# Fixed issue order for the end of the down projection: residual, norm, transposes and the next block's modulated input

A Trainium2 kernel in Tile, reviewed for correctness before it was run.

## The reference

~~~python
import jax
import jax.numpy as jnp
from jax import lax
import numpy as np
D_MODEL = 1024
BATCH = 1
SEQ = 256
DEPTH = 2
GRID_W = 64
CTX_LEN = 256
N_MOD = 9
D_FF = 2816
GLA_HEADS = 4
GLA_DK = 64
GLA_DV = 128
GLA_GATE_RANK = 16
GLA_TAU = 16.0
GLA_CHUNK = 64
FOURIER_GROUPS = 4
FOURIER_CH = 128
MLA_HEADS = 8
MLA_NOPE = 64
MLA_ROPE = 32
MLA_V = 64
MLA_Q_RANK = 384
MLA_KV_RANK = 256
ROPE_BASE = 10000.0
Q_BLOCK = 128
N_BRANCH = 3
BRANCH_W = 512
EPS = 1e-6
IN_SPLIT = (
    ('gla_q', GLA_HEADS * GLA_DK),
    ('gla_k', GLA_HEADS * GLA_DK),
    ('gla_v', GLA_HEADS * GLA_DV),
    ('gla_g', GLA_HEADS * GLA_DV),
    ('gla_a_f', GLA_GATE_RANK),
    ('gla_a_b', GLA_GATE_RANK),
    ('fourier', FOURIER_GROUPS * FOURIER_CH),
    ('mla_cq', MLA_Q_RANK),
    ('mla_ckv', MLA_KV_RANK),
    ('mla_kr', MLA_ROPE),
    ('gates', N_BRANCH * D_MODEL),
)
D_IN = sum(s for _, s in IN_SPLIT)
kernel_name = 'hybrid_gla_fnet_mla_macaron'
def _rmsnorm(x, g):
    xf = x.astype(jnp.float32)
    y = xf * lax.rsqrt(jnp.mean(xf * xf, axis=-1, keepdims=True) + EPS)
    return (y * g.astype(jnp.float32)).astype(x.dtype)
def _modulation(cond, w, b):
    m = jax.nn.silu(cond) @ w + b
    return jnp.split(m[:, None, :], N_MOD, axis=-1)
def _half_ffn(x, mod, g_pre, g_post, wg, wu, wd):
    shift, scale, gate = mod
    h = _rmsnorm(x, g_pre) * (1 + scale) + shift
    y = (jax.nn.silu(h @ wg) * (h @ wu)) @ wd
    return x + 0.5 * gate * _rmsnorm(y, g_post)
def _split_in(z):
    out = {}
    off = 0
    for name, size in IN_SPLIT:
        out[name] = z[..., off:off + size]
        off += size
    return out
def _axial_rope_tables(n):
    ROWS = n // GRID_W
    rows = jnp.repeat(jnp.arange(ROWS, dtype=jnp.float32), GRID_W)
    cols = jnp.tile(jnp.arange(GRID_W, dtype=jnp.float32), ROWS)
    half = MLA_ROPE // 2
    inv_freq = ROPE_BASE ** (-jnp.arange(0, half, 2, dtype=jnp.float32) / half)
    ang_r = rows[:, None] * inv_freq
    ang_c = cols[:, None] * inv_freq
    return (jnp.cos(ang_r)[:, None], jnp.sin(ang_r)[:, None], jnp.cos(ang_c)[:, None], jnp.sin(ang_c)[:, None])
def _rotate(x, cos, sin):
    h = x.shape[-1] // 2
    x1, x2 = x[..., :h], x[..., h:]
    return jnp.concatenate([x1 * cos - x2 * sin, x2 * cos + x1 * sin], axis=-1)
def _rope2d(x, tabs):
    cr, sr, cc, sc = tabs
    xf = x.astype(jnp.float32)
    a = MLA_ROPE // 2
    out = jnp.concatenate([_rotate(xf[..., :a], cr, sr), _rotate(xf[..., a:], cc, sc)], axis=-1)
    return out.astype(x.dtype)
def _gla_chunked(q, k, v, log_a, s0):
    b, n, h, dk = q.shape
    dv = v.shape[-1]
    nc = n // GLA_CHUNK
    def chunks(t):
        return t.astype(jnp.float32).reshape(b, nc, GLA_CHUNK, h, t.shape[-1]).transpose(1, 0, 3, 2, 4)
    tril = jnp.tril(jnp.ones((GLA_CHUNK, GLA_CHUNK), bool))[:, :, None]
    def step(state, inp):
        qc, kc, vc, gc = inp
        cum = jnp.cumsum(gc, axis=2)
        rel = jnp.where(tril, cum[:, :, :, None, :] - cum[:, :, None, :, :], -jnp.inf)
        attn = jnp.einsum('bhtd,bhtsd,bhsd->bhts', qc, jnp.exp(rel), kc)
        out = jnp.einsum('bhts,bhse->bhte', attn, vc) + jnp.einsum('bhtd,bhde->bhte', qc * jnp.exp(cum), state)
        tot = cum[:, :, -1:, :]
        state = jnp.exp(tot)[:, :, 0, :, None] * state + jnp.einsum('bhsd,bhse->bhde', kc * jnp.exp(tot - cum), vc)
        return state, out
    s_fin, o = lax.scan(step, s0, (chunks(q), chunks(k), chunks(v), chunks(log_a)))
    return o.transpose(1, 0, 3, 2, 4).reshape(b, n, h, dv), s_fin
def _gla_branch(z, s0_f, s0_b, w_dec, b_dec, g_norm):
    b, n, _ = z['gla_q'].shape
    dt = z['gla_v'].dtype
    def heads(t, d):
        return t.reshape(b, n, GLA_HEADS, d)
    q = heads(z['gla_q'], GLA_DK) * GLA_DK ** -0.5
    k = heads(z['gla_k'], GLA_DK)
    v = heads(z['gla_v'], GLA_DV)
    la_f = heads(jax.nn.log_sigmoid((z['gla_a_f'] @ w_dec[0] + b_dec[0]).astype(jnp.float32)) / GLA_TAU, GLA_DK)
    la_b = heads(jax.nn.log_sigmoid((z['gla_a_b'] @ w_dec[1] + b_dec[1]).astype(jnp.float32)) / GLA_TAU, GLA_DK)
    o_f, s_f = _gla_chunked(q, k, v, la_f, s0_f)
    o_b, s_b = _gla_chunked(q[:, ::-1], k[:, ::-1], v[:, ::-1], la_b[:, ::-1], s0_b)
    o = (o_f + o_b[:, ::-1]).astype(dt)
    y = _rmsnorm(o, g_norm) * jax.nn.silu(heads(z['gla_g'], GLA_DV))
    return y.reshape(b, n, GLA_HEADS * GLA_DV), s_f, s_b
def _fourier(f):
    b, n, _ = f.shape
    g = f.astype(jnp.float32).reshape(b, n, FOURIER_GROUPS, FOURIER_CH)
    y = jnp.fft.fft2(g, axes=(1, 3), norm='ortho').real
    return y.reshape(b, n, FOURIER_GROUPS * FOURIER_CH).astype(f.dtype)
def _mla_project(z, q_norm, w_uq, kv_norm, w_ukv):
    b, n, _ = z['mla_cq'].shape
    q = (_rmsnorm(z['mla_cq'], q_norm) @ w_uq).reshape(b, n, MLA_HEADS, MLA_NOPE + MLA_ROPE)
    kv = (_rmsnorm(z['mla_ckv'], kv_norm) @ w_ukv).reshape(b, n, MLA_HEADS, MLA_NOPE + MLA_V)
    return q[..., :MLA_NOPE], q[..., MLA_NOPE:], kv[..., :MLA_NOPE], z['mla_kr'], kv[..., MLA_NOPE:]
def _mla_context_attention(qn, qr, kn, kr, v):
    scale = (MLA_NOPE + MLA_ROPE) ** -0.5
    s = jnp.einsum('bqhd,bkhd->bhqk', qn, kn) + jnp.einsum('bqhr,bkr->bhqk', qr, kr)
    p = jax.nn.softmax(s.astype(jnp.float32) * scale, axis=-1).astype(v.dtype)
    o = jnp.einsum('bhqk,bkhe->bqhe', p, v)
    return o.reshape(o.shape[0], o.shape[1], MLA_HEADS * MLA_V)
def _mla_latent_attention(qn, qr, kn, kr, v, kn_c, kr_c, v_c):
    b, n, h, _ = qn.shape
    nb = n // Q_BLOCK
    scale = (MLA_NOPE + MLA_ROPE) ** -0.5
    def blocks(t):
        return t.reshape(b, nb, Q_BLOCK, *t.shape[2:]).swapaxes(0, 1)
    def attend(blk):
        qn_i, qr_i = blk
        s_lat = jnp.einsum('bqhd,bkhd->bhqk', qn_i, kn) + jnp.einsum('bqhr,bkr->bhqk', qr_i, kr)
        s_ctx = jnp.einsum('bqhd,bkhd->bhqk', qn_i, kn_c) + jnp.einsum('bqhr,bkr->bhqk', qr_i, kr_c)
        s = jnp.concatenate([s_lat, s_ctx], axis=-1).astype(jnp.float32) * scale
        p = jax.nn.softmax(s, axis=-1).astype(v.dtype)
        return jnp.einsum('bhqk,bkhe->bqhe', p[..., :n], v) + jnp.einsum('bhqk,bkhe->bqhe', p[..., n:], v_c)
    o = lax.map(attend, (blocks(qn), blocks(qr)))
    return o.swapaxes(0, 1).reshape(b, n, h * MLA_V)
def _merge(ya, yb, yc, gates, w_branch, w_out):
    g = jax.nn.sigmoid(gates.astype(jnp.float32)).astype(ya.dtype)
    ga, gb, gc = jnp.split(g, N_BRANCH, axis=-1)
    m = ga * (ya @ w_branch[0]) + gb * (yb @ w_branch[1]) + gc * (yc @ w_branch[2])
    return m @ w_out
def _token_mixing(xl, xc, mod_l, mod_c, g_pre, g_post, w_in, w_dec, b_dec, g_gla, q_norm, w_uq, kv_norm, w_ukv, w_branch, w_out, rope, ctx_out):
    shift_l, scale_l, gate_l = mod_l
    shift_c, scale_c, gate_c = mod_c
    hl = _rmsnorm(xl, g_pre) * (1 + scale_l) + shift_l
    hc = _rmsnorm(xc, g_pre) * (1 + scale_c) + shift_c
    zl = _split_in(hl @ w_in)
    zc = _split_in(hc @ w_in)
    zero = jnp.zeros((xc.shape[0], GLA_HEADS, GLA_DK, GLA_DV), jnp.float32)
    ya_c, s_f, s_b = _gla_branch(zc, zero, zero, w_dec, b_dec, g_gla)
    ya_l, _, _ = _gla_branch(zl, s_f, s_b, w_dec, b_dec, g_gla)
    yb_l = _fourier(zl['fourier'])
    qn_c, qr_c, kn_c, kr_c, v_c = _mla_project(zc, q_norm, w_uq, kv_norm, w_ukv)
    qn_l, qr_l, kn_l, kr_l, v_l = _mla_project(zl, q_norm, w_uq, kv_norm, w_ukv)
    qr_l = _rope2d(qr_l, rope)
    kr_l = _rope2d(kr_l[:, :, None, :], rope)[:, :, 0, :]
    yc_l = _mla_latent_attention(qn_l, qr_l, kn_l, kr_l, v_l, kn_c, kr_c, v_c)
    xl = xl + gate_l * _rmsnorm(_merge(ya_l, yb_l, yc_l, zl['gates'], w_branch, w_out), g_post)
    if ctx_out:
        yb_c = _fourier(zc['fourier'])
        yc_c = _mla_context_attention(qn_c, qr_c, kn_c, kr_c, v_c)
        xc = xc + gate_c * _rmsnorm(_merge(ya_c, yb_c, yc_c, zc['gates'], w_branch, w_out), g_post)
    return xl, xc
def setup_inputs(seed: int = 0) -> dict:
    key = jax.random.key(seed)
    ks = jax.random.split(key, 21)
    L, D = DEPTH, D_MODEL
    def nrm(k, shape, scale=1.0):
        return scale * jax.random.normal(k, shape, jnp.float32)
    return {
        'x': nrm(ks[0], (BATCH, SEQ, D)),
        'c': nrm(ks[1], (BATCH, D)),
        'ctx': nrm(ks[2], (BATCH, CTX_LEN, D)),
        'c_ctx': nrm(ks[3], (D,)),
        'w_mod': nrm(ks[4], (L, D, N_MOD * D), 0.5 * D ** -0.5),
        'b_mod': nrm(ks[5], (L, N_MOD * D), 0.01),
        'norm_pre': 1.0 + nrm(ks[6], (L, 3, D), 0.02),
        'norm_post': 1.0 + nrm(ks[7], (L, 3, D), 0.02),
        'ffn_w_gate': nrm(ks[8], (L, 2, D, D_FF), D ** -0.5),
        'ffn_w_up': nrm(ks[9], (L, 2, D, D_FF), D ** -0.5),
        'ffn_w_down': nrm(ks[10], (L, 2, D_FF, D), D_FF ** -0.5),
        'w_in': nrm(ks[11], (L, D, D_IN), D ** -0.5),
        'gla_w_decay': nrm(ks[12], (L, 2, GLA_GATE_RANK, GLA_HEADS * GLA_DK), GLA_GATE_RANK ** -0.5),
        'gla_b_decay': nrm(ks[13], (L, 2, GLA_HEADS * GLA_DK), 0.01),
        'gla_norm': 1.0 + nrm(ks[14], (L, GLA_DV), 0.02),
        'mla_q_norm': 1.0 + nrm(ks[15], (L, MLA_Q_RANK), 0.02),
        'mla_w_uq': nrm(ks[16], (L, MLA_Q_RANK, MLA_HEADS * (MLA_NOPE + MLA_ROPE)), MLA_Q_RANK ** -0.5),
        'mla_kv_norm': 1.0 + nrm(ks[17], (L, MLA_KV_RANK), 0.02),
        'mla_w_ukv': nrm(ks[18], (L, MLA_KV_RANK, MLA_HEADS * (MLA_NOPE + MLA_V)), MLA_KV_RANK ** -0.5),
        'w_branch': nrm(ks[19], (L, N_BRANCH, BRANCH_W, D), BRANCH_W ** -0.5),
        'w_out': nrm(ks[20], (L, D, D), D ** -0.5),
    }
def reference(x, c, ctx, c_ctx, w_mod, b_mod, norm_pre, norm_post, ffn_w_gate, ffn_w_up, ffn_w_down, w_in, gla_w_decay, gla_b_decay, gla_norm, mla_q_norm, mla_w_uq, mla_kv_norm, mla_w_ukv, w_branch, w_out):
    rope = _axial_rope_tables(x.shape[1])
    xl, xc = x, ctx
    for layer in range(DEPTH):
        last = layer == DEPTH - 1
        mod_l = _modulation(c, w_mod[layer], b_mod[layer])
        mod_c = _modulation(c_ctx[None, :], w_mod[layer], b_mod[layer])
        ffn_a = (norm_pre[layer, 0], norm_post[layer, 0], ffn_w_gate[layer, 0], ffn_w_up[layer, 0], ffn_w_down[layer, 0])
        ffn_b = (norm_pre[layer, 2], norm_post[layer, 2], ffn_w_gate[layer, 1], ffn_w_up[layer, 1], ffn_w_down[layer, 1])
        xl = _half_ffn(xl, mod_l[0:3], *ffn_a)
        xc = _half_ffn(xc, mod_c[0:3], *ffn_a)
        xl, xc = _token_mixing(xl, xc, mod_l[3:6], mod_c[3:6], norm_pre[layer, 1], norm_post[layer, 1], w_in[layer], gla_w_decay[layer], gla_b_decay[layer], gla_norm[layer], mla_q_norm[layer], mla_w_uq[layer], mla_kv_norm[layer], mla_w_ukv[layer], w_branch[layer], w_out[layer], rope, not last)
        xl = _half_ffn(xl, mod_l[6:9], *ffn_b)
        if not last:
            xc = _half_ffn(xc, mod_c[6:9], *ffn_b)
    return xl
_drawn_inputs = setup_inputs
def setup_inputs(seed=0):
    import zlib
    import numpy as np
    out = dict(_drawn_inputs(seed))
    spreads = {}
    factors = {'b_mod': 2.719,
     'norm_pre': 3.586,
     'norm_post': 5.411,
     'gla_b_decay': 8.0,
     'gla_norm': 8.0,
     'mla_q_norm': 8.0,
     'mla_kv_norm': 8.0}
    for name, (base, spread) in spreads.items():
        noise = np.random.default_rng([zlib.crc32(name.encode()), seed]).standard_normal(out[name].shape)
        drawn = base * np.exp(spread * noise) if base else spread * noise
        out[name] = jnp.asarray(drawn.astype(out[name].dtype))
    for name, factor in factors.items():
        out[name] = (out[name] * factor).astype(out[name].dtype)
    return out
~~~

## The kernel before

This version passed the check below.

Parts that the change does not touch are left out, as marked.

~~~python
from contextlib import ExitStack
import numpy as np
import concourse.bass as bass
import concourse.tile as tile
from concourse import mybir
F32 = mybir.dt.float32
F32R = mybir.dt.float32r
U32 = mybir.dt.uint32
AF = mybir.ActivationFunctionType
ALU = mybir.AluOpType
AX = mybir.AxisListType
PSUM = bass.MemoryType.PSUM
L = 2
D = 1024
NT = 8
FM = 22
M0 = 3
EPS = 1e-6
TAU = 1.0 / 16.0
SM = 96.0 ** -0.5
UNIT = 1024
SUB = 512
RAW_BUFS = 4
FIRST_BUFS = 4
C_BUFS = 37
SUB_AHEAD = 8, 9
PER = 5
PER_ATT = 4
HOLD_D, HOLD_O = 6, 8
V_PRE, V_POST, V_BMOD, V_GLAN, V_QN, V_KVN, V_BDEC, NV = 0, 48, 96, 240, 242, 248, 252, 260
C_ID, C_ONE, C_R, C_MASK, C_MH, C_32, NC_ = 0, 128, 256, 384, 544, 548, 549
X_, K_, V_, G_, CKV_, CQ_, FO_, GA_ = 0, 1, 5, 9, 13, 15, 18, 22
ORDER = ((0, 1, 2), (1, 0, 3))
DFT = (0, 128, 256, 385, 512, 641)
N_DFT = DFT[-1]
class _Nil:
    def __getattr__(self, _):
        return self
    def __call__(self, *a, **k):
        return self
    def __getitem__(self, _):
        return self
    def __enter__(self):
        return self
    def __exit__(self, *a):
        return False
class Stream:
    def __init__(self, k, order=None):
        self.k, self.order, self.dry = k, order, order is None
        self.seen = []
        self.cur = None
        if self.dry:
            return
        self.subs = []
        self.unit_subs = []
        for u, (key, n, raw) in enumerate(order):
            ids = []
            if raw:
                ids.append(len(self.subs))
                self.subs.append((u, 0, n, True))
            else:
                h = n if n <= SUB else ((n // 128 + 1) // 2) * 128
                for o in range(0, n, h):
                    ids.append(len(self.subs))
                    self.subs.append((u, o, min(h, n - o), False))
            self.unit_subs.append(ids)
        self.dma = 0
        self.held = [], []
        self.raw_t = {}
        self.left = [len(s) for s in self.unit_subs]
        self.done_units = 0
        self.split = 0
        self.parts = {}
        self.u = -1
        self.s = -1
    def _done(self, u):
        self.left[u] -= 1
        if self.left[u] == 0:
            self.raw_t.pop(u)
    def load(self):
# ... lines 81 to 85 left out
        t = k.c([n], f"raw{self.dma}") if first else k.raw_p.tile([128, n], F32, tag="raw", name=f"raw{self.dma}")
        self.held[first].append(self.dma)
        k.nc.sync.dma_start(t, k.src(key))
        self.raw_t[self.dma] = t
        self.dma += 1
    def pump(self):
        k, nc = self.k, self.k.nc
        moved = True
        while moved:
            moved = False
            while self.dma < len(self.order):
                first = self.order[self.dma][0][0] == "wm0"
                n = FIRST_BUFS if first else RAW_BUFS
                if len(self.held[first]) >= n and self.left[self.held[first][-n]]:
                    break
                self.load()
                moved = True
            while self.split < len(self.subs):
                u, o, n, raw = self.subs[self.split]
                if raw:
# ... lines 106 to 113 left out
                nc.scalar.copy(hi, w)
                nc.vector.tensor_tensor(lo, w, hi.bitcast(F32), ALU.subtract)
                self.parts[self.split] = (hi, lo, n)
                self._done(u)
                self.split += 1
                moved = True
    def unit(self, key, n, raw=False):
        if self.dry:
            self.seen.append((key, n, raw))
# ... lines 123 to 135 left out
    def next(self, n=128):
        if self.dry:
            return _Nil(), _Nil()
        hi, lo, size = self.cur
        if hi is None or self.pos >= size:
            if self.cur[0] is not None:
                self.parts.pop(self.s)
            self.s += 1
# ... lines 144 to 150 left out
class K:
    def __init__(self, nc, tc, io, order=None):
        self.nc, self.tc, self.io = nc, tc, io
        self.dry = order is None
        self.W = Stream(self, order)
    def src(self, key):
        name, idx, a, b = key
        ap = self.io[name][idx]
        return ap if a is None else ap[:, a:b]
    def pools(self, ctx):
        P = lambda **k: ctx.enter_context(self.tc.tile_pool(**k))
# ... lines 162 to 169 left out
        self.mm_p = P(name="mm", bufs=3, space=PSUM)
        self.aux_p = P(name="aux", bufs=5, space=PSUM)
    def c(self, shape, name, dt=F32):
        return self.c_p.tile([128] + list(shape), dt, tag="c", name=name)
    def rows(self, n, name, dt=F32):
        ts = [self.c([min(2, n - j), 512], f"{name}{j}", dt) for j in range(0, n, 2)]
        return [ts[j // 2][:, j % 2, :] for j in range(n)]
    def split_rows(self, n, name):
        return [self.rows(n, name + w, F32R) for w in "hl"]
    def s(self, name, shape=(512,), dt=F32):
        return self.s_p.tile([128] + list(shape), dt, tag="s", name=name)
    def f(self, name, shape):
        return self.f_p.tile([128] + list(shape), F32, tag="f", name=name)
    def t(self, name, n=256):
        return self.t_p.tile([128, n], F32, tag="t", name=name)
    def v(self, name, n):
        return self.v_p.tile([128, n], F32, tag=f"v{n}", name=name)
    def mm(self, name):
        return self.mm_p.tile([128, 512], F32, tag="mm", name=name)
    def aux(self, name, shape=(512,)):
        return self.aux_p.tile([128] + list(shape), F32, tag="aux", name=name)
    def setup(self):
        nc, c = self.nc, self.const
        self.cond = c.tile([128, NT, 32], F32, name="cond")
        self.cst = c.tile([128, NC_], F32, name="cst")
        self.vec = c.tile([128, NV], F32, name="vec")
        self.wdec = c.tile([64, 2, 256], F32, name="wdec")
        self.x = c.tile([128, 4, D], F32, name="x")
        self.sink = c.tile([128, D], F32, name="sink")
        nc.scalar.dma_start(self.cond, self.io["cond"])
        for j in range(4):
            nc.sync.dma_start(self.x[:, j, :], self.io["x"][j])
        nc.scalar.dma_start(self.cst, self.io["cst"])
        nc.scalar.dma_start(self.vec, self.io["vec"])
        nc.scalar.activation(self.cond, self.cond, AF.Silu)
        self.ident = self.cst[:, C_ID:C_ID + 128]
        self.ones = self.cst[:, C_ONE:C_ONE + 128]
        self.modv = [[None] * 9 for _ in range(L)]
    def setup_late(self):
        nc = self.nc
        nc.scalar.dma_start(self.wdec, self.io["wdec"])
        self.gnh = self.const.tile([128, L], F32, name="gnh")
        nc.vector.tensor_scalar(self.gnh, self.vec[:, V_GLAN:V_GLAN + L], 0.5, None, ALU.mult)
        self.cond_rows()
    def cond_rows(self):
# ... lines 215 to 219 left out
        self.junk = self.c([1024], "junk")
    def mod_finish(self, l, i, m, ts=slice(0, NT)):
        nc = self.nc
        n = ts.stop - ts.start
        o = V_BMOD + (l * 9 + i) * NT
        mt = m[:, ts, :]
        vb = lambda o: self.vec[:, o + ts.start:o + ts.stop].unsqueeze(2).broadcast_to([128, n, 2])
        nc.vector.tensor_tensor(mt, mt, vb(o), ALU.add)
        which, part = divmod(i, 3)
        g = (l * 3 + which) * NT
        if part == 1:
            nc.vector.scalar_tensor_tensor(mt, mt, 1.0, vb(V_PRE + g), ALU.add, ALU.mult)
        elif part == 2:
            nc.vector.scalar_tensor_tensor(mt, mt, 1.0 if which == 1 else 0.5, vb(V_POST + g), ALU.mult, ALU.mult)
    def mod_tile(self, name):
        m = self.const.tile([128, 32], F32, name=name)
        self.nc.gpsimd.memset(m, 0.0)
        return m, m.rearrange("p (r t) -> p t r", r=2)[:, 0:NT, :]
    def mod_chunk(self, l, i):
        nc = self.nc
        whole, m = self.mod_tile(f"m{l}_{i}")
        rs = [1] if l == L - 1 and i > 4 else [0, 1]
        for t in range(NT):
            w = self.W.unit(("wmod", (l, i, t), None, None), 1024, raw=True)
            for r in rs:
                nc.vector.scalar_tensor_tensor(w if r else self.junk, w, 1.0, self.cbc[r], ALU.mult, ALU.mult,
                                               accum_out=m[:, t, r:r + 1])
            self.W.raw_done()
# ... lines 248 to 251 left out
        if i % 3 == 2:
            rows = self.dram_p.tile([32, 128], F32, tag="rows", name=f"rows{l}_{i}")
# ... lines 254 to 283 left out
    def start(self):
        nc = self.nc
        self.new_h("h00")
        mps = self.aux("mod")
        m2 = [self.mod_tile(f"m0_{a}")[1] for a in range(2)]
        self.modv[0][0:2] = m2
        ss, v, r = self.v("xs", 4), self.v("xv", 4), self.v("xr", 4)
        for j in range(4):
            xj = self.x[:, j, :]
            if j % 2:
                nc.vector.scalar_tensor_tensor(self.c([D], "xsq"), xj, 1.0 / D, xj, ALU.mult, ALU.mult, accum_out=ss[:, j:j + 1])
            else:
                nc.scalar.activation(self.sink, xj, AF.Square, scale=D ** -0.5, accum_out=ss[:, j:j + 1])
        nc.vector.tensor_scalar(v, ss, EPS, None, ALU.add)
        nc.gpsimd.tensor_tensor(r, v, self.cst[:, C_MH:C_MH + 4], ALU.pow)
        self.first_mod(0, m2, mps)
        nt = [self.c([2, 512], f"nt{u}") for u in range(4)]
        for hf in range(2):
            ns = []
            for j in (2 * hf, 2 * hf + 1):
                ns.append(self.c([D], f"n{j}"))
                if j % 2:
                    nc.vector.tensor_scalar(ns[-1], self.x[:, j, :], r[:, j:j + 1], None, ALU.mult)
                else:
                    nc.scalar.activation(ns[-1], self.x[:, j, :], AF.Copy, scale=r[:, j:j + 1])
            for u, p in enumerate(self.turned(ns)):
                (nc.scalar.copy if u % 2 else nc.vector.tensor_copy)(nt[u][:, :, 256 * hf:256 * hf + 256], p)
        pg = [self.mm("pg") for _ in range(M0)]
        pu = [self.aux("pu") for _ in range(M0)]
        for t in range(NT):
            if t:
                self.first_mod(t, m2, mps)
            for hf in range(2):
                self.pre_tile(0, 0, hf, t, nt[t // 2][:, t % 2, 256 * hf:256 * hf + 256])
            self.W.unit(("wgu0", (t,), None, None), M0 * 256)
            for m in range(M0):
                for p in (pg[m], pu[m]):
                    hi, lo = self.W.next()
                    self.acc(p, hi, lo, self.hi[t], self.lo[t], t == 0, t == NT - 1)
            if t == 3:
                self.setup_late()
        return list(zip(pg, pu))
    def rstd(self, sqs, invd, name):
        return self.rstd_of(self.sums(sqs, name), invd, name)
    def sums(self, sqs, name, n=256):
        nc = self.nc
        cps = self.aux(name + "c")
        for c in range(n // 128):
            for i, sq in enumerate(sqs):
                nc.tensor.matmul(cps[:, c:c + 1], lhsT=sq[:, 128 * c:128 * c + 128], rhs=self.ones[:, 0:1],
                                 start=i == 0, stop=i == len(sqs) - 1)
        return cps[:, 0:n // 128]
    def rstd_of(self, sums, invd, name):
        nc = self.nc
        nb = sums.shape[1] if not self.dry else 0
        v = self.v(name + "v", nb)
        nc.vector.tensor_scalar(v, sums, invd, EPS, ALU.mult, ALU.add)
        r = self.v(name + "r", nb)
        nc.gpsimd.tensor_tensor(r, v, self.cst[:, C_MH:C_MH + nb], ALU.pow)
        bc = self.aux(name + "b")
        for c in range(nb):
            nc.tensor.matmul(bc[:, 128 * c:128 * c + 128], lhsT=r[:, c:c + 1].broadcast_to([128, 128]), rhs=self.ident,
                             start=True, stop=True)
        return bc[:, 0:128 * nb]
    def new_h(self, name):
        self.hi, self.lo = self.split_rows(NT, name)
    def turned(self, ns):
        out = [self.aux("pt", (2, 256)) for _ in range(4)]
        for j, n in enumerate(ns):
            self.turn_tile(out, j, n)
        return out
    def turn_tile(self, out, j, n):
        for t in range(NT):
            self.nc.tensor.transpose(out[t // 2][:, t % 2, 128 * j:128 * j + 128], n[:, 128 * t:128 * t + 128], self.ident)
    def pre_tile(self, l, which, hf, t, n):
        nc = self.nc
        sl = slice(256 * hf, 256 * hf + 256)
        A, B = self.modv[l][3 * which + 1][:, t, hf:hf + 1], self.modv[l][3 * which][:, t, hf:hf + 1]
        tmp = self.t("pnt")
        hi, lo = self.hi[t][:, sl], self.lo[t][:, sl]
        nc.scalar.activation(hi, n, AF.Identity, bias=B, scale=A)
        nc.vector.tensor_scalar(tmp, n, A, B, ALU.mult, ALU.add)
        nc.vector.tensor_tensor(lo, tmp, hi.bitcast(F32), ALU.subtract)
    def norm_of(self, sa, sb):
        nc = self.nc
        v, r = self.v("nv", 1), self.v("nr", 1)
        nc.vector.scalar_tensor_tensor(v, sa, EPS, sb, ALU.add, ALU.add)
        nc.gpsimd.tensor_tensor(r, v, self.cst[:, C_MH:C_MH + 1], ALU.pow)
        return r
    def residual(self, j, ss, out):
        nc = self.nc
        r = self.norm_of(ss[:, 0:1], ss[:, 1:2])
        sx = self.v("sx", 2)
        for h in range(2):
            sl = slice(512 * h, 512 * h + 512)
            xj = self.x[:, j, sl]
            nc.vector.scalar_tensor_tensor(xj, self.y[j][:, sl], r, xj, ALU.mult, ALU.add)
            if out:
                nc.sync.dma_start(self.io["out"][j - 2][:, sl], xj)
            else:
                nc.scalar.activation(self.sink[:, sl], xj, AF.Square, scale=D ** -0.5, accum_out=sx[:, h:h + 1])
        if out:
            return None
        r = self.norm_of(sx[:, 0:1], sx[:, 1:2])
        n = self.c([D], f"n{j}")
        nc.vector.tensor_scalar(n, self.x[:, j, :], r, None, ALU.mult)
        return n
    def acc(self, ps, hi, lo, rhi, rlo, first, last):
        nc = self.nc
        nc.tensor.matmul(ps, lhsT=hi, rhs=rhi, start=first, stop=False)
        nc.tensor.matmul(ps, lhsT=hi, rhs=rlo, start=False, stop=False)
        nc.tensor.matmul(ps, lhsT=lo, rhs=rhi, start=False, stop=last)
    def dense(self, key, rhi, rlo, t0, name):
        ps = self.mm(name)
        nk = len(rhi)
        self.W.unit(key, nk * 128)
        for kt in range(nk):
            hi, lo = self.W.next()
            self.acc(ps[:, t0:512], hi, lo, rhi[kt][:, t0:512], rlo[kt][:, t0:512], kt == 0, kt == nk - 1)
        return ps
    def dense_pair(self, keys, t0, names):
        if t0:
            self.late()
            return [self.dense(k, self.hi, self.lo, t0, n) for k, n in zip(keys, names)]
        out, blocks = [], []
        for key, n in zip(keys, names):
            self.W.unit(key, 1024)
            blocks.append([self.W.next() for _ in range(NT)])
            out.append((self.aux if len(out) > 2 else self.mm)(n))
        for hf in range(2):
            sl = slice(256 * hf, 256 * hf + 256)
            for kt in range(NT):
                for ps, bl in zip(out, blocks):
                    hi, lo = bl[kt]
                    self.acc(ps[:, sl], hi, lo, self.hi[kt][:, sl], self.lo[kt][:, sl], kt == 0, kt == NT - 1)
                if hf == 0 and kt == NT - 3:
                    self.late()
        return out
    def halves(self, t0):
        return range(t0 // 256, 2)
    def down(self, key, ahi, alo, t0, gate, name, nxt, hold):
        nc = self.nc
        n = len(ahi)
        tiles = range(t0 // 128, 4)
        y = self.y = {j: self.c([D], f"{name}y{j}") for j in tiles}
        ss = {j: self.v(f"ss{j}", 2) for j in tiles}
        g = None
        def mul(ps, kt, w, j):
            sl = slice(128 * j, 128 * j + 128)
            hi, lo = ahi[kt][:, sl], alo[kt][:, sl]
            nc.tensor.matmul(ps, lhsT=hi, rhs=w[0], start=kt == 0, stop=False)
            nc.tensor.matmul(ps, lhsT=hi, rhs=w[1], start=False, stop=False)
            nc.tensor.matmul(ps, lhsT=lo, rhs=w[0], start=False, stop=kt == n - 1)
        def evac(ps, j, h):
            sl = slice(512 * h, 512 * h + 512)
            nc.scalar.activation(self.sink[:, sl], ps, AF.Square, scale=D ** -0.5, accum_out=ss[j][:, h:h + 1])
            nc.vector.tensor_tensor(y[j][:, sl], ps, g[j // 2][:, sl], ALU.mult)
        for h in range(2):
            ps = {j: (self.mm if h and j < 3 else self.aux)(name) for j in tiles}
            held = []
            for kt in range(n):
                if kt % 2 == 0:
                    self.W.unit(key(h, kt // 2), 1024)
                w = self.W.next(512)
                if h and kt >= n - hold:
                    held.append((kt, w))
                else:
                    for j in tiles:
                        mul(ps[j], kt, w, j)
                if g is None and kt == 1:
                    g = self.gate_rows(*gate, self.halves(t0))
                if kt % 2:
                    yield
            if h == 0:
                for j in tiles:
                    evac(ps[j], j, h)
        ns = {}
        turned = None
        if nxt:
            self.new_h(f"h{nxt[0]}{nxt[1]}")
        for j in tiles:
            for kt, w in held:
                mul(ps[j], kt, w, j)
            evac(ps[j], j, 1)
            ns[j] = self.residual(j, ss[j], nxt is None)
            if j == 2 and t0 == 0 and nxt:
                turned = [self.aux("pt", (2, 256)) for _ in range(4)]
                self.turn_tile(turned, 0, ns[0])
            yield
        def half(hf, banks):
            for t in range(NT):
                self.pre_tile(*nxt, hf, t, banks[t // 2][:, t % 2, :])
        if nxt:
            if t0 == 0:
                self.turn_tile(turned, 1, ns[1])
                half(0, turned)
            self.late = lambda: half(1, self.turned([ns[2], ns[3]]))
    def ffn(self, l, i, t0, nxt):
        nc = self.nc
        ahi, alo = [], []
        pend = None
        def epi(m, pg, pu):
            sg = self.s("sg")
            nc.scalar.activation(sg[:, t0:512], pg[:, t0:512], AF.Silu)
            nc.vector.tensor_tensor(sg[:, t0:512], sg[:, t0:512], pu[:, t0:512], ALU.mult)
            if m % 2 == 0:
                self.at = self.split_rows(2, f"a{m}")
            h, lo = self.at[0][m % 2], self.at[1][m % 2]
            nc.scalar.copy(h[:, t0:512], sg[:, t0:512])
            nc.vector.tensor_tensor(lo[:, t0:512], sg[:, t0:512], h[:, t0:512].bitcast(F32), ALU.subtract)
            ahi.append(h)
            alo.append(lo)
        key = lambda m, w: ("wgu", (l, i, m, w), None, None)
        if (l, i) == (0, 0):
            ps = self.start()
            self.mods = [self.mod_chunk(a, b) for a in range(L) for b in range(9) if (a, b) > (0, 1)]
        else:
            if self.mods:
                self.cond_rows()
            ps = []
            for m in range(0, 2, 2):
                ms = range(2)
                p = self.dense_pair([key(m_, w) for m_ in ms for w in range(2)], t0, ["pg", "pu"] * len(ms))
                ps += [(p[j], p[j + 1]) for j in range(0, len(p), 2)]
        for m, p in enumerate(ps):
            epi(m, *p)
        for m in range(len(ps), FM):
            pg = self.dense(key(m, 0), self.hi, self.lo, t0, "pg")
            yield
            pu = self.dense(key(m, 1), self.hi, self.lo, t0, "pu")
            epi(m, pg, pu)
            yield
        yield from self.down(lambda h, u: ("wd", (l, i, h, u), None, None), ahi, alo, t0, (l, 6 * i + 2), "d", nxt, HOLD_D)
    def mixer(self, l, ctx_out, nxt):
        nc = self.nc
        t0 = 0 if ctx_out else 256
        self.two = ctx_out
        W = self.W
        tabq = self.c([2, 512], "tabq")
        nc.scalar.dma_start(tabq, self.io["tabq"])
        def zin(idx, tt, name):
# ... lines 525 to 528 left out
        zr = self.s("zr")
        nc.vector.tensor_tensor(zr[64:128, :], zx[64:128, :], tabq[64:128, 0, :], ALU.mult)
        ps = self.aux("rk")
        nc.tensor.matmul(ps, lhsT=self.cst[64:128, C_R:C_R + 128], rhs=zr[64:128, :], start=True, stop=True)
        rk = self.s("rks")
        nc.scalar.copy(rk, ps)
# ... lines 535 to 537 left out
        for j in range(2):
# ... lines 539 to 541 left out
            ps = zin(K_ + 1 + 2 * j, t0, "zq")
            nc.scalar.activation(kq[j][1][:, t0:512], ps[:, t0:512], AF.Copy, scale=0.125)
            yield
        vt = self.rows(4, "vt")
        pv = [self.aux(f"v{c}") for c in range(4)]
        for u in range(4):
            W.unit(("win", (l, V_ + u), None, None), 1024)
            for j in range(2):
                kt = 2 * u + j
                hi, lo = W.next(512)
                for c in range(4):
                    sl = slice(128 * c, 128 * c + 128)
                    nc.tensor.matmul(pv[c], lhsT=self.hi[kt][:, sl], rhs=hi, start=kt == 0, stop=False)
                    nc.tensor.matmul(pv[c], lhsT=self.hi[kt][:, sl], rhs=lo, start=False, stop=False)
                    nc.tensor.matmul(pv[c], lhsT=self.lo[kt][:, sl], rhs=hi, start=False, stop=kt == NT - 1)
            yield
        for c in range(4):
# ... lines 559 to 561 left out
        for pr in range(2):
            sg = self.c([2, 512], "sgl")
            for j in range(2):
                ps = zin(G_ + 2 * pr + j, t0, "zg")
                th = self.s("th")
                nc.scalar.activation(th[:, t0:512], ps[:, t0:512], AF.Tanh, scale=0.5)
                nc.vector.scalar_tensor_tensor(sg[:, j, t0:512], th[:, t0:512], 1.0, ps[:, t0:512], ALU.add, ALU.mult)
                yield
            glas.append(self.gla(l, t0, pr, dec[pr], kq[pr], vt, sg, ya))
        for g in glas:
            self.add_chain(g)
        def normed(idx, n, tt, nv, name):
            z = self.rows(n, name + "z")
            accq = None
            for j in range(n):
# ... lines 577 to 579 left out
                nc.scalar.activation(sq[:, tt:512], ps[:, tt:512], AF.Square)
                if accq is None:
                    accq = sq
                else:
                    nc.gpsimd.tensor_tensor(accq[:, tt:512], accq[:, tt:512], sq[:, tt:512], ALU.add)
                yield
            rows = self.rows(2 * n, name, F32R)
            out = [rows[:n], rows[n:]]
            for hf in self.halves(tt):
                sl = slice(256 * hf, 256 * hf + 256)
                bc = self.rstd([accq[:, sl]], 1.0 / (128 * n), name)
                for j in range(n):
                    tmp = self.t(name + "t")
                    nc.vector.scalar_tensor_tensor(tmp, z[j][:, sl], self.vec[:, nv + j:nv + j + 1], bc, ALU.mult, ALU.mult)
                    nc.scalar.copy(out[0][j][:, sl], tmp)
                    nc.vector.tensor_tensor(out[1][j][:, sl], tmp, out[0][j][:, sl].bitcast(F32), ALU.subtract)
            self.ret = out
        yield from normed(CKV_, 2, 0, V_KVN + 2 * l, "ckv")
# ... lines 598 to 608 left out
        def keys(p):
# ... lines 610 to 615 left out
            for j in range(2):
                a, b = slice(64 * j, 64 * j + 64), slice(64 - 64 * j, 128 - 64 * j)
                nc.scalar.copy(hi[j][a, :], ps[a, :])
                nc.vector.tensor_tensor(lo[j][a, :], ps[a, :], hi[j][a, :].bitcast(F32), ALU.subtract)
                nc.scalar.copy(hi[j][b, :], rk[b, :])
                nc.gpsimd.tensor_tensor(lo[j][b, :], rk[b, :], hi[j][b, :].bitcast(F32), ALU.subtract)
            return hi, lo
        vm = self.rows(4, "vm")
        W.unit(("wukv", (l,), None, None), 1024)
        pv = [self.aux(f"vm{c}") for c in range(4)]
        for kt in range(2):
            hi, lo = W.next(512)
            for c in range(4):
                sl = slice(128 * c, 128 * c + 128)
                nc.tensor.matmul(pv[c], lhsT=ckv[0][kt][:, sl], rhs=hi, start=kt == 0, stop=False)
                nc.tensor.matmul(pv[c], lhsT=ckv[0][kt][:, sl], rhs=lo, start=False, stop=False)
                nc.tensor.matmul(pv[c], lhsT=ckv[1][kt][:, sl], rhs=hi, start=False, stop=kt == 1)
        for c in range(4):
            (nc.scalar.copy if c % 2 else nc.vector.tensor_copy)(vm[c], pv[c])
        yield
        yc = [[], []]
        def attention():
            pend = None
            for p in range(4):
# ... lines 640 to 642 left out
                for hh in range(2):
                    ps = self.dense(("wuq", (l, 2 * p + hh), None, None), cq[0], cq[1], t0, "uq")
                    q, hi = self.s("qs")[:, t0:512], qhi[hh][:, t0:512]
                    nc.vector.tensor_tensor(q, ps[:, t0:512], tabq[:, hh, t0:512], ALU.mult)
                    nc.scalar.copy(hi, q)
                    nc.vector.tensor_tensor(qlo[hh][:, t0:512], q, hi.bitcast(F32), ALU.subtract)
                    yield
                for hf in self.halves(t0):
                    for qt in range(2):
                        prs = []
                        for hh in range(2):
                            prs.append(self.scores(hf, qt, (qhi[hh], qlo[hh]), (kk[0][hh], kk[1][hh])))
                            if hh and pend:
                                self.values(*pend, vm, yc)
                            yield
                        pend = (p, hf, qt, prs)
            self.values(*pend, vm, yc)
        att = attention()
# ... lines 661 to 665 left out
        def gate(b, m):
            ps = zin(GA_ + 8 * b + m, t0, "ga")
            x = self.s("tg")[:, t0:512]
            nc.scalar.activation(x, ps[:, t0:512], AF.Tanh, scale=0.5)
            return x
        def branch(b, m, x):
            ps = self.mm("br")
            for kt in range(4):
                if kt == 0 and b != 1:
                    W.unit(("wbr", (l, m), 512 * b, 1024 if b == 0 else 1536), 1024 if b == 0 else 512)
                hi, lo = W.next()
                self.acc(ps[:, t0:512], hi, lo, ys[b][0][kt][:, t0:512], ys[b][1][kt][:, t0:512], kt == 0, kt == 3)
            nc.vector.scalar_tensor_tensor(x, x, 1.0, ps[:, t0:512], ALU.add, ALU.mult)
        for m in range(NT):
            x = []
# ... lines 681 to 686 left out
            for b in range(2):
                branch(b, m, x[b])
            nc.gpsimd.tensor_tensor(part[m][:, t0:512], x[0], x[1], ALU.add)
            yield
        self.drain(att)
        for m in range(NT):
# ... lines 693 to 695 left out
            mh, ml = mhi[m][:, t0:512], mlo[m][:, t0:512]
            nc.vector.tensor_tensor(x, x, part[m][:, t0:512], ALU.add)
            nc.scalar.activation(mh, x, AF.Copy, scale=0.5)
            nc.vector.scalar_tensor_tensor(ml, x, 0.5, mh.bitcast(F32), ALU.mult, ALU.subtract)
            yield
        yield from self.down(lambda h, u: ("wout", (l, h, u), None, None), mhi, mlo, t0, (l, 5), "o", nxt, HOLD_O)
    def decays(self, l, zx):
        nc = self.nc
        work = []
        cgs = [self.c([2, 512], f"cg{pr}") for pr in range(2)]
        for pr in range(2):
            for d in range(2):
                ps = self.aux("zd")
                nc.tensor.matmul(ps, lhsT=self.wdec[32 * d:32 * d + 32, l, 128 * pr:128 * pr + 128],
                                 rhs=zx[32 * d:32 * d + 32, :], start=True, stop=True)
                o = V_BDEC + (l * 2 + d) * 2 + pr
                bd = self.vec[:, o:o + 1]
                e, mz = self.s("e"), cgs[pr][:, d, :]
                nc.scalar.activation(e, ps, AF.Abs, bias=bd)
                nc.vector.tensor_scalar(mz, ps, bd, 0.0, ALU.add, ALU.min)
                work.append((pr, d, e, mz))
        for pr, d, e, mz in work:
            nc.scalar.activation(e, e, AF.Exp, scale=-1.0)
        for pr, d, e, mz in work:
            nc.scalar.activation(e, e, AF.Ln, bias=self.ones[:, 0:1])
        for pr, d, e, mz in work:
            nc.vector.tensor_tensor(e, mz, e, ALU.subtract)
            for c in range(4):
                o_, i_ = mz[:, 128 * c:128 * c + 128], e[:, 128 * c:128 * c + 128]
                if d:
                    o_, i_ = o_[:, ::-1], i_[:, ::-1]
                nc.vector.tensor_tensor_scan(o_, self.ones, i_, 0.0, ALU.mult, ALU.add)
        out = []
        for pr in range(2):
            cg = cgs[pr]
            ex = self.c([2, 512], "ex")
            nc.scalar.activation(ex, cg, AF.Exp, scale=TAU)
            kt_ = self.c([2, 384], "kt")
            for d in range(2):
                for i, c in enumerate(ORDER[d]):
                    j = 128 * c + (0 if d else 127)
                    nc.vector.tensor_tensor(kt_[:, d, 128 * i:128 * i + 128], cg[:, d, j:j + 1].broadcast_to([128, 128]),
                                            cg[:, d, 128 * c:128 * c + 128], ALU.subtract)
            nc.scalar.activation(kt_, kt_, AF.Exp, scale=TAU)
            et = self.v("et", 8)
            for d in range(2):
# ... lines 742 to 744 left out
    def gla(self, l, t0, pr, dec, kq, vt, sg, ya):
# ... lines 746 to 748 left out
        for d in range(2):
            for i, c in enumerate(ORDER[d]):
                o = kt_[:, d, 128 * i:128 * i + 128]
                nc.gpsimd.tensor_tensor(o, o, k[:, 128 * c:128 * c + 128], ALU.mult)
        qx = self.c([2, 512], "qx")
        for d in range(2):
            nc.vector.tensor_tensor(qx[:, d, t0:512], ex[:, d, t0:512], q[:, t0:512], ALU.mult)
        yield
        ktt = self.c([2, 384], "ktt")
        for d in range(2):
            ps = self.aux("ktp")
            for i in range(3):
                sl = slice(128 * i, 128 * i + 128)
# ... lines 762 to 765 left out
        for d in range(2):
            ps = self.aux("u")
            for i, c in enumerate(ORDER[d]):
                for hh in range(2):
                    h = 2 * pr + hh
# ... lines 771 to 774 left out
            for i in (1, 2):
                c = ORDER[d][i]
                nc.vector.scalar_tensor_tensor(st[:, d, 128 * i:128 * i + 128], st[:, d, 128 * i - 128:128 * i],
                                               et[:, 4 * d + c:4 * d + c + 1], ps[:, 128 * i:128 * i + 128], ALU.mult, ALU.add)
        yield
        where = ({1: 0, 2: 1, 3: 2}, {0: 0, 3: 1, 2: 2})
        n = 512 - t0
        nch = n // 128
        sl = slice(t0, 512)
        big = [self.aux(f"big{hh}")[:, 0:n].rearrange("p (c t) -> p c t", t=128) for hh in range(2)]
        A = self.c([2, nch, 128], "A")
        dm = self.s("dm", (2, nch, 32))
        for lv, B in enumerate((64, 32, 16, 8, 4, 2, 1, 0)):
            if B:
# ... lines 789 to 792 left out
                cm, gm = cv[0][:, :, 0, B - 1:B].broadcast_to([128, nb, B]), cv[1][:, :, 1, 0:1].broadcast_to([128, nb, B])
                nc.vector.tensor_tensor(fa[1][:, :, 1, :], cv[0][:, :, 1, :], cm, ALU.subtract)
                nc.vector.tensor_tensor(fa[1][:, :, 0, :], cv[1][:, :, 0, :], gm, ALU.subtract)
                if B > 1:
                    nc.vector.tensor_tensor(fa[0][:, :, 0, :], cm, cv[0][:, :, 0, :], ALU.subtract)
                    nc.vector.tensor_tensor(fa[0][:, :, 1, :], gm, cv[1][:, :, 1, :], ALU.subtract)
                    nc.scalar.activation(f, f, AF.Exp, scale=TAU)
                    kl = f[:, 0]
                    nc.gpsimd.tensor_tensor(kl, kl, k[:, sl], ALU.mult)
                else:
                    nc.scalar.activation(f[:, 1], f[:, 1], AF.Exp, scale=TAU)
# ... lines 804 to 810 left out
            if B >= 16:
                M = max(B, 32)
# ... lines 813 to 882 left out
    def fourier(self, t0, zf, yb):
# ... lines 884 to 887 left out
        for g2 in range(2):
# ... lines 889 to 891 left out
            for hf in self.halves(t0):
                sl = slice(256 * hf, 256 * hf + 256)
                x = zf[g2][:, :, sl]
                X = self.f("fX", (2, 2, 128))
# ... lines 896 to 904 left out
                P = self.f("fP", (2, 2, 128))
# ... lines 906 to 923 left out
                yield
    def scores(self, hf, qt, q, kk):
        nc = self.nc
        n = 256 + 256 * hf
# ... lines 928 to 938 left out
        return pr
    def values(self, p, hf, qt, prs, vm, yc):
        nc = self.nc
        nk = 2 + 2 * hf
# ... lines 943 to 1118 left out
def kernel(**inputs):
# ... lines 1120 to 1123 left out
    io = {k: nc.dram_tensor(k, v.shape, mybir.dt.from_np(v.dtype), kind="ExternalInput").ap() for k, v in arrays.items()}
    io["out"] = nc.dram_tensor("out", (2, 128, D), F32, kind="ExternalOutput").ap()
# ... lines 1126 to 1131 left out
~~~

## The change

The end of each down projection hands over to the next block: held matmuls, evacuation, residual, RMS norm, transposes and the first half of the next modulated input. This change moves that stretch into `seam` and pins its order on PE, DVE, ACT and Pool with `manual_schedule`. `pre_tile` now alternates between a DVE path and an ACT plus Pool path to balance the engines. The middle and last products of `acc` are swapped so that `rlo` is needed last, and `late()` is called one step earlier.

~~~diff
--- before.py
+++ after.py
@@ -30,8 +30,9 @@
 V_PRE, V_POST, V_BMOD, V_GLAN, V_QN, V_KVN, V_BDEC, NV = 0, 48, 96, 240, 242, 248, 252, 260
 C_ID, C_ONE, C_R, C_MASK, C_MH, C_32, NC_ = 0, 128, 256, 384, 544, 548, 549
 X_, K_, V_, G_, CKV_, CQ_, FO_, GA_ = 0, 1, 5, 9, 13, 15, 18, 22
 ORDER = ((0, 1, 2), (1, 0, 3))
+SEAM = {mybir.EngineType.PE, mybir.EngineType.DVE, mybir.EngineType.Activation, mybir.EngineType.Pool}
 DFT = (0, 128, 256, 385, 512, 641)
 N_DFT = DFT[-1]
 class _Nil:
     def __getattr__(self, _):
@@ -361,19 +362,24 @@
         A, B = self.modv[l][3 * which + 1][:, t, hf:hf + 1], self.modv[l][3 * which][:, t, hf:hf + 1]
         tmp = self.t("pnt")
         hi, lo = self.hi[t][:, sl], self.lo[t][:, sl]
         nc.scalar.activation(hi, n, AF.Identity, bias=B, scale=A)
-        nc.vector.tensor_scalar(tmp, n, A, B, ALU.mult, ALU.add)
-        nc.vector.tensor_tensor(lo, tmp, hi.bitcast(F32), ALU.subtract)
-    def norm_of(self, sa, sb):
-        nc = self.nc
-        v, r = self.v("nv", 1), self.v("nr", 1)
-        nc.vector.scalar_tensor_tensor(v, sa, EPS, sb, ALU.add, ALU.add)
-        nc.gpsimd.tensor_tensor(r, v, self.cst[:, C_MH:C_MH + 1], ALU.pow)
+        if t % 2 == 0:
+            nc.vector.tensor_scalar(tmp, n, A, B, ALU.mult, ALU.add)
+            nc.vector.tensor_tensor(lo, tmp, hi.bitcast(F32), ALU.subtract)
+        else:
+            nc.scalar.activation(tmp, n, AF.Identity, bias=B, scale=A)
+            nc.gpsimd.tensor_tensor(lo, tmp, hi.bitcast(F32), ALU.subtract)
+    def mean_eps(self, sa, sb):
+        v = self.v("nv", 1)
+        self.nc.vector.scalar_tensor_tensor(v, sa, EPS, sb, ALU.add, ALU.add)
+        return v
+    def root(self, v):
+        r = self.v("nr", 1)
+        self.nc.gpsimd.tensor_tensor(r, v, self.cst[:, C_MH:C_MH + 1], ALU.pow)
         return r
-    def residual(self, j, ss, out):
-        nc = self.nc
-        r = self.norm_of(ss[:, 0:1], ss[:, 1:2])
+    def residual(self, j, r, out):
+        nc = self.nc
         sx = self.v("sx", 2)
         for h in range(2):
             sl = slice(512 * h, 512 * h + 512)
             xj = self.x[:, j, sl]
@@ -381,19 +387,18 @@
             if out:
                 nc.sync.dma_start(self.io["out"][j - 2][:, sl], xj)
             else:
                 nc.scalar.activation(self.sink[:, sl], xj, AF.Square, scale=D ** -0.5, accum_out=sx[:, h:h + 1])
-        if out:
-            return None
-        r = self.norm_of(sx[:, 0:1], sx[:, 1:2])
+        return sx
+    def normed_x(self, j, r):
         n = self.c([D], f"n{j}")
-        nc.vector.tensor_scalar(n, self.x[:, j, :], r, None, ALU.mult)
+        self.nc.vector.tensor_scalar(n, self.x[:, j, :], r, None, ALU.mult)
         return n
     def acc(self, ps, hi, lo, rhi, rlo, first, last):
         nc = self.nc
         nc.tensor.matmul(ps, lhsT=hi, rhs=rhi, start=first, stop=False)
-        nc.tensor.matmul(ps, lhsT=hi, rhs=rlo, start=False, stop=False)
-        nc.tensor.matmul(ps, lhsT=lo, rhs=rhi, start=False, stop=last)
+        nc.tensor.matmul(ps, lhsT=lo, rhs=rhi, start=False, stop=False)
+        nc.tensor.matmul(ps, lhsT=hi, rhs=rlo, start=False, stop=last)
     def dense(self, key, rhi, rlo, t0, name):
         ps = self.mm(name)
         nk = len(rhi)
         self.W.unit(key, nk * 128)
@@ -415,9 +420,9 @@
             for kt in range(NT):
                 for ps, bl in zip(out, blocks):
                     hi, lo = bl[kt]
                     self.acc(ps[:, sl], hi, lo, self.hi[kt][:, sl], self.lo[kt][:, sl], kt == 0, kt == NT - 1)
-                if hf == 0 and kt == NT - 3:
+                if hf == 0 and kt == NT - 4:
                     self.late()
         return out
     def halves(self, t0):
         return range(t0 // 256, 2)
@@ -456,28 +461,43 @@
                     yield
             if h == 0:
                 for j in tiles:
                     evac(ps[j], j, h)
-        ns = {}
-        turned = None
         if nxt:
             self.new_h(f"h{nxt[0]}{nxt[1]}")
+        with self.tc.manual_schedule(engines=SEAM):
+            self.seam(list(tiles), held, ps, mul, evac, ss, nxt)
+    def seam(self, tiles, held, ps, mul, evac, ss, nxt):
+        full, last = len(tiles) == 4, tiles[-1]
+        ns, sx = {}, {}
+        turned = [self.aux("pt", (2, 256)) for _ in range(4)] if full and nxt else None
+        def half(hf, banks, ts=range(NT)):
+            for t in ts:
+                self.pre_tile(*nxt, hf, t, banks[t // 2][:, t % 2, :])
+        def close(j):
+            ns[j] = self.normed_x(j, self.root(self.mean_eps(sx[j][:, 0:1], sx[j][:, 1:2])))
         for j in tiles:
-            for kt, w in held:
+            for i, (kt, w) in enumerate(held):
+                if turned and j == last and 3 * i == 2 * len(held):
+                    self.turn_tile(turned, 1, ns[1])
                 mul(ps[j], kt, w, j)
+            if turned and j == last:
+                half(0, turned, range(2))
             evac(ps[j], j, 1)
-            ns[j] = self.residual(j, ss[j], nxt is None)
-            if j == 2 and t0 == 0 and nxt:
-                turned = [self.aux("pt", (2, 256)) for _ in range(4)]
+            if nxt and j > tiles[0]:
+                close(j - 1)
+            r = self.root(self.mean_eps(ss[j][:, 0:1], ss[j][:, 1:2]))
+            if turned and j == last:
+                half(0, turned, range(2, 4))
+            sx[j] = self.residual(j, r, nxt is None)
+            if turned and j == last - 1:
                 self.turn_tile(turned, 0, ns[0])
-            yield
-        def half(hf, banks):
-            for t in range(NT):
-                self.pre_tile(*nxt, hf, t, banks[t // 2][:, t % 2, :])
         if nxt:
-            if t0 == 0:
-                self.turn_tile(turned, 1, ns[1])
-                half(0, turned)
+            if turned:
+                half(0, turned, range(4, 6))
+            close(last)
+            if turned:
+                half(0, turned, range(6, NT))
             self.late = lambda: half(1, self.turned([ns[2], ns[3]]))
     def ffn(self, l, i, t0, nxt):
         nc = self.nc
         ahi, alo = [], []
~~~

## The check

The check is the build for the chip, then a run in the instruction-level simulator with its race detector on. The run must end, and the outputs must be finite and agree with the reference within bounds. The ways it can end:

A. it passes
B. a data race: two accesses to the same memory (SBUF, PSUM or DRAM) that nothing orders, a PSUM bank conflict among them
C. a semaphore race: a wait that different increments can meet, or an increment or clear that is not ordered with a wait and can change what the wait sees
D. deadlock or hang: instructions wait on each other for ever, whether the build finds the cycle, the simulator stops, or the run times out
E. NaN or inf turns up in an output or on the way
F. wrong values: finite, but they differ from the reference by more than the check allows
G. a read of memory that was never written or still holds another tile's data, or an access out of bounds
H. the build refuses the kernel: no space, an operand or instruction that the hardware rules do not allow, or a check of the builder such as low-precision accumulation
I. the chip stops the program with an error

## The review, before the run

**Transposes into `turned`.** This is the riskiest place. `turned` is four aux tiles of shape (2, 256). `turn_tile(out, j, n)` writes only columns `128 * j : 128 * j + 128` of each 256-column row. `pre_tile` reads all 256 columns through `banks[t // 2][:, t % 2, :]`. Both `turn_tile(turned, 0, ns[0])` and `turn_tile(turned, 1, ns[1])` must therefore run before `half(0, turned, range(2))`.

The first runs at `j == last - 1`. The second runs only inside the held loop, under `3 * i == 2 * len(held)`.

- FFN: `n = 22` and `HOLD_D = 6`, so kt 16..21 are held and `len(held) = 6`. The test is `3 * i == 12`, true at i = 4.
- Mixer: the loops over `mhi[m]` and the four `wout` units per half give `n = 8`. `HOLD_O = 8` holds every kt, so `len(held) = 8`. The test is `3 * i == 16`, which no integer meets.

The old code called `turn_tile(turned, 1, ns[1])` unconditionally after the loop. No such fallback remains.

The layer-0 mixer has `ctx_out` true, so `t0 = 0` and four tiles, and an FFN follows it, so `nxt` is set. `turned` is therefore live there. `half(0, ...)` then reads columns 128..255 of both rows in all four banks, and nothing has written them in these tiles. The banks come from the five-slot aux tag. Earlier 512-wide tiles used those slots, among them the h = 0 accumulators of this same `down`. The bytes still belong to a released tile, which the simulator refuses; bytes never touched at all would be NaN. The layer-1 mixer has `t0 = 256`, so `turned` is None and it is safe.

**PSUM slots.** At h = 1, tiles 0..2 use the three mm slots and tile 3 uses one aux slot. With the four `turned` banks that is five of five aux. The h = 0 accumulators are evacuated before the seam. `late()` takes four aux after `turned` has been read. This fits.

**Order inside the seam.** Each value is produced before use in program order. `close(j - 1)` reads the `sx` written one trip earlier. `ns[0]` exists from j = 1 and `ns[1]` from j = 2, both before their transposes. `r` is made before `residual`. At most one `sx` awaits its `close` when the next is written. No slot the seam needs appears to be released only by a later seam instruction.

**Weight splits.** Splits pumped ahead may wait for slots that the held matmuls free inside the seam. This is safe if the manual block orders only its own instructions. If the block also had to follow all earlier ACT and DVE work, it could deadlock at build. This is the second doubt, since the pool sizes are not shown.

**Fewer yields.** Each `down` loses one yield per row tile, so modulation fillers advance slightly less before `pre_tile` reads `modv`. The driver is not shown. The risk is small.

**`pre_tile`, odd t.** ACT writes `hi` and `tmp`, and Pool subtracts from SBUF only, so Pool never touches PSUM. Tile orders these accesses. The values match the DVE path apart from rounding.

**`acc`.** The same three products are issued; `start` stays on the first and `stop` moves to the new last. Safe.

**PSUM accumulation.** Transposes interleave with the open group in `ps[3]`, but in other banks, so that group's written bits survive.

**`residual` with `out`.** The returned `sx` is unwritten but never read, because `close` is guarded by `nxt`. Safe.

**Dry pass.** `_Nil` supports `with`, calls and indexing, so the extra context manager works.

Least trust: `3 * i == 2 * len(held)` with eight held blocks.

A 4%, B 2%, C 1%, D 8%, E 5%, F 3%, G 72%, H 4%, I 1%.

Forecast: G

## The result

The version read memory that it had not written, or went out of bounds.

~~~text
RuntimeError: Attempt to read data for psum tensor pt_8014 (id: 301) accessed memory that's potentially conflicting with
  - ao_6920 (line 191, 
~~~

## The repair

A later version passed the same check. Against the failing version:

~~~diff
--- before.py
+++ after.py
@@ -471,19 +471,19 @@
         ns, sx = {}, {}
         turned = [self.aux("pt", (2, 256)) for _ in range(4)] if full and nxt else None
         def half(hf, banks, ts=range(NT)):
             for t in ts:
                 self.pre_tile(*nxt, hf, t, banks[t // 2][:, t % 2, :])
         def close(j):
             ns[j] = self.normed_x(j, self.root(self.mean_eps(sx[j][:, 0:1], sx[j][:, 1:2])))
         for j in tiles:
             for i, (kt, w) in enumerate(held):
-                if turned and j == last and 3 * i == 2 * len(held):
+                if turned and j == last and i == 2 * len(held) // 3:
                     self.turn_tile(turned, 1, ns[1])
                 mul(ps[j], kt, w, j)
             if turned and j == last:
                 half(0, turned, range(2))
             evac(ps[j], j, 1)
             if nxt and j > tiles[0]:
                 close(j - 1)
             r = self.root(self.mean_eps(ss[j][:, 0:1], ss[j][:, 1:2]))
             if turned and j == last:
~~~

## Why

The fault is a scheduling test that one of its two callers can never satisfy.

In `seam`, the second row tile is transposed only here:

`if turned and j == last and 3 * i == 2 * len(held):`
`self.turn_tile(turned, 1, ns[1])`

`held` collects the blocks with `kt >= n - hold` in the second half of `down`. The FFN has n = 22 and `HOLD_D` = 6, so six blocks are held, the test is `3 * i == 12`, and trip i = 4 meets it. The mixer contracts over eight tiles and `HOLD_O` is 8, so all eight blocks are held. The test becomes `3 * i == 16`; i runs over 0..7, so `3 * i` takes 0, 3, ..., 15, 18, 21 and never 16. The call is skipped without notice. The old code made it after the tile loop whenever `turned` was in use, whatever the number of held blocks, and no such call remains there.

The skipped call does harm where `turned` exists, which needs four row tiles and a following block. The layer-0 mixer has both. The layer-1 mixer starts at `t0 = 256`, has two tiles and sets `turned` to None.

In the layer-0 mixer the order of events is:

1. At j = 2, `turn_tile(turned, 0, ns[0])` writes columns 0..127 of each 256-column row in the four `pt` tiles.
2. At j = 3, the loop over `held` ends without the second call, so columns 128..255 are never written.
3. `half(0, turned, range(2))` calls `pre_tile`, which reads `banks[t // 2][:, t % 2, :]`, all 256 columns.

Half of each such read covers bytes that this `pt` tile never wrote. The slots come from the five-slot aux tag, so those bytes still count as an earlier tile's. The message says this: a read of psum tensor `pt_8014` touched memory that potentially conflicts with `ao_6920`. Line 191, counted from the printed file plus the added `SEAM` line, is the `return` in `aux`, so `ao_6920` is an aux tile.

The other printed users of `pt` banks, `start` and `late`, call `turned` with two row tiles and so fill every column.

The repair is one line: `i == 2 * len(held) // 3`. For six blocks it gives 4, the same trip as before. For eight it gives 16 // 3 = 5. For any non-empty `held` the value lies in range, so the call is made exactly once at j = `last`, before the first `half(0, ...)`. `ns[1]` is ready, because `close(1)` runs in trip j = 2. Columns 128..255 now receive the right data before they are read, so this cures the fault and does not merely silence the check.

The repair leaves every other part of the change as it was: the alternating paths in `pre_tile`, the new order in `acc`, the earlier `late()`, `manual_schedule` and the lost yields. The repaired version passed with all of them, so none caused the failure.

Some points stay open. The message is cut off, so the reading instruction and any further conflicting tiles are unknown. The call that allocates `ao` is in the lines left out, as is the line that builds `mhi`; its length of eight follows from the loops over `range(NT)` and the 1024-wide contraction.

## On a chip

Yes: by the code, context tokens 128 to 255 entering the FFN after the layer-0 mixer would be built from whatever the banks last held, and those rows reach the output through layer 1. The PSUM skill page says that nothing resets PSUM data within a process, so a chip would be expected to return the stale values with no error; the failing version was not run on one.

## The review in hindsight

The review was right in both letter and cause. The deciding step was to evaluate `3 * i == 2 * len(held)` with the numbers of each caller: 12 for `HOLD_D`, met at i = 4, and 16 for `HOLD_O`, met by no integer. It then compared this with the old call after the loop, which did not depend on `held`, and checked which mixer has `turned` live.

It also followed the columns: `turn_tile` with j = 0 fills only half of each row, while `pre_tile` reads the whole row. That turned a skipped call into an unwritten read.

The second doubt, a deadlock over weight splits under `manual_schedule`, did not materialise: the repaired version keeps that block and passes. As an example of an earlier slot user the review gave the h = 0 accumulators of the same `down`; the visible part of the message names `ao_6920` instead. That does not touch the argument, which needed only some earlier aux tile.

## What to carry to other kernels

When an unconditional producer call is moved inside a loop under an equality test, evaluate the test for every caller's trip count. An exact-fraction test such as `3 * i == 2 * n` never fires when n is not a multiple of 3, whereas `i == 2 * n // 3` always names a valid trip for n ≥ 1. When several calls each fill part of a PSUM tile, confirm that every part is written on every path before a read of the full width. PSUM keeps old data, so on a chip a missing part can show up as stale values.
